# A change to a kernel

A Trainium2 kernel in raw Bass. Each change is traced through the code before it is run; then its result is given, and at the end why.

## The inputs

From the reference program:

~~~python
D_MODEL = 1024
BATCH = 1
SEQ = 256
DEPTH = 2
CONV_CH = 512
CONV_K = 3
GLA_HEADS = 4
GLA_DK = 64
GLA_DV = 128
GLA_KW = GLA_HEADS * GLA_DK
GLA_VW = GLA_HEADS * GLA_DV
GLA_RANK = 16
GLA_TAU = 16.0
GLA_CHUNK = 64
N_BRANCH = 2
IN_SIZES = (CONV_CH, CONV_CH, CONV_CH, GLA_KW, GLA_KW, GLA_VW, GLA_VW, GLA_RANK, D_MODEL, D_MODEL)
IN_COLS = 3 * CONV_CH + 2 * GLA_KW + 2 * GLA_VW + GLA_RANK + 2 * D_MODEL
D_FF = 2816
N_EXPERTS = 8
TOP_K = 2
D_FF_EXPERT = 3584
N_DENSE = (DEPTH + 1) // 2
N_MOE = DEPTH // 2
EPS = 1e-6
kernel_name = "hybrid_conv_gla_moe_block"
_drawn_inputs = setup_inputs
def setup_inputs(seed: int = 0) -> dict:
    key = jax.random.key(seed)
    ks = jax.random.split(key, 24)
    f32 = jnp.float32
    def nrm(k, shape, fan_in):
        return jax.random.normal(k, shape, f32) * (fan_in ** -0.5)
    def gain(k, shape):
        return 1.0 + 0.02 * jax.random.normal(k, shape, f32)
    return {
        "x": jax.random.normal(ks[0], (BATCH, SEQ, D_MODEL), f32),
        "ln1_g": gain(ks[1], (DEPTH, D_MODEL)),
        "w_in": nrm(ks[2], (DEPTH, D_MODEL, IN_COLS), D_MODEL),
        "w_a2": nrm(ks[3], (DEPTH, GLA_RANK, GLA_KW), GLA_RANK),
        "b_a": 0.1 * jax.random.normal(ks[4], (DEPTH, GLA_KW), f32),
        "conv_w": nrm(ks[5], (DEPTH, CONV_K, CONV_CH), CONV_K),
        "gla_norm_g": gain(ks[6], (DEPTH, GLA_DV)),
        "w_branch": nrm(ks[7], (DEPTH, N_BRANCH, CONV_CH, D_MODEL), CONV_CH),
        "w_out": nrm(ks[8], (DEPTH, D_MODEL, D_MODEL), D_MODEL),
        "ln2_g": gain(ks[9], (DEPTH, D_MODEL)),
        "ffn_w_gate": nrm(ks[10], (N_DENSE, D_MODEL, D_FF), D_MODEL),
        "ffn_w_up": nrm(ks[11], (N_DENSE, D_MODEL, D_FF), D_MODEL),
        "ffn_w_down": nrm(ks[12], (N_DENSE, D_FF, D_MODEL), D_FF),
        "w_router": nrm(ks[13], (N_MOE, D_MODEL, N_EXPERTS), D_MODEL),
        "moe_w_gate": nrm(ks[14], (N_MOE, N_EXPERTS, D_MODEL, D_FF_EXPERT), D_MODEL),
        "moe_w_up": nrm(ks[15], (N_MOE, N_EXPERTS, D_MODEL, D_FF_EXPERT), D_MODEL),
        "moe_w_down": nrm(ks[16], (N_MOE, N_EXPERTS, D_FF_EXPERT, D_MODEL), D_FF_EXPERT),
        "final_g": gain(ks[17], (D_MODEL,)),
    }
def setup_inputs(seed=0):
    import zlib
    import numpy as np
    out = dict(_drawn_inputs(seed))
    spreads = {}
    factors = {}
    for name, (base, spread) in spreads.items():
        noise = np.random.default_rng([zlib.crc32(name.encode()), seed]).standard_normal(out[name].shape)
        drawn = base * np.exp(spread * noise) if base else spread * noise
        out[name] = __import__('jax').numpy.asarray(drawn.astype(out[name].dtype))
    for name, factor in factors.items():
        out[name] = (out[name] * factor).astype(out[name].dtype)
    return out
~~~

## The kernel

This version passes the check below. Parts that the changes do not touch are left out, as marked.

~~~python
from contextlib import ExitStack
import numpy as np
import concourse.bass as bass
from concourse import mybir
F32 = mybir.dt.float32
F32R = mybir.dt.float32r
I32 = mybir.dt.int32
F16 = mybir.dt.float16
ALU = mybir.AluOpType
ACT = mybir.ActivationFunctionType
AX = mybir.AxisListType
P = 128
D = 1024
SEQ = 256
TB = SEQ // P
KT = D // P
# ... lines 17 to 22 left out
DV = 128
# ... lines 24 to 28 left out
L = 64
NCH = SEQ // L
FF = 2816
# ... lines 32 to 40 left out
H = 6
# ... lines 42 to 55 left out
UNIT_NAMES = (["alow"] + [w[0] for w in WIN[2:]] + [f"ya{n}" for n in range(4)] + [f"yb{n}" for n in range(4)]
              + [f"wo{n}" for n in range(4)])
UNIT = {name: n for n, name in enumerate(UNIT_NAMES)}
UNIT_BANK = {"v0": 4, "v1": 5, **{name: n % 4 for n, name in enumerate(UNIT_NAMES)}}
# ... lines 60 to 62 left out
STEPS = FF // 256
# ... lines 64 to 97 left out
K_ID, K_PW = 0, 128
# ... lines 99 to 125 left out
def trunk(nc, x_d, ln1_d, w_in_d, w_al_d, w_a2_d, small_d, gla_g_d, w_br_d, w_out_d, ln2_d, fg_d, fu_d, fd_d,
          w_r_d, eg_d, eu_d, ed_d, fin_d, const_d, out_d):
    with ExitStack() as ctx:
        def sb(name, shape, dt=F32):
            return ctx.enter_context(nc.sbuf_tensor(name, shape, dt))
        def sem(name):
            return ctx.enter_context(nc.semaphore(name))
        bank = [ctx.enter_context(nc.psum_tensor(f"bank{n}", [P, 512], F32)) for n in range(8)]
# ... lines 134 to 144 left out
        xt_hi = sb("xt_hi", [P, KT, SEQ], F32R)
        xt_lo = sb("xt_lo", [P, KT, SEQ], F32R)
# ... lines 147 to 149 left out
        fh_hi, fh_lo = (area[:, n * 1024:(n + 1) * 1024].rearrange("p (s k t) -> p s k t", s=2, k=2) for n in (0, 1))
# ... lines 151 to 186 left out
        al_raw = carve(3072, DEPTH, KT, RANK)
        one_row = carve(3072 + DEPTH * KT * RANK, P)[0:1, :]
        al = carve(10248, SEQ)
        KEPT = WORK - 4096
        assert KEPT >= max(R * CHUNK, 12808)
        hn = carve(KEPT, TB, D)
        gate = carve(KEPT, 2, KT, SEQ)
        sg = carve(KEPT + 2048, 512)
        hf = carve(KEPT + 2560, 2, 512)
        rt = carve(KEPT + 3584, 512)
        lt = hf[0:NE, 0, 0:SEQ]
        ex = carve(WORK_SLOTS * CHUNK, GROUPS, KT, 32)
# ... lines 199 to 226 left out
        ident = const[:, K_ID:K_ID + P]
        ones = const[:, K_ONE:K_ONE + P]
        params_in = sem("params_in")
        base_in, mix_in = sem("base_in"), sem("mix_in")
        x_in = [sem("x_in0"), sem("x_in1")]
        gain_in, gain_spread = sem("gain_in"), sem("gain_spread")
        al_in, al_hi, al_lo, al_full = (sem(n) for n in ("al_in", "al_hi", "al_lo", "al_full"))
        raw_in = [sem(f"raw_in{n}") for n in range(R)]
        moe_in = [sem(f"moe_in{n}") for n in range(RING)]
        half_used = sem("half_used")
        hi_done, lo_done, piece_used = sem("hi_done"), sem("lo_done"), sem("piece_used")
        turned = sem("turned")
        y_full = sem("y_full")
        x_new = sem("x_new")
        sq_done, hn_done = sem("sq_done"), sem("hn_done")
        sq_half, ms_done, rs_done, oms_done, ors_done = (
            sem(n) for n in ("sq_half", "ms_done", "rs_done", "oms_done", "ors_done"))
        th_done, tl_done = sem("th_done"), sem("tl_done")
        dve_step, act_step, pool_step = sem("dve_step"), sem("act_step"), sem("pool_step")
        al_done, z_full, z_read, abs_done, log_done, b_done = (sem(n) for n in (
            "al_done", "z_full", "z_read", "abs_done", "log_done", "b_done"))
        q_done, k_done, v_done, xc_done, silu_done, gate_done, gs_done = (sem(n) for n in (
            "q_done", "k_done", "v_done", "xc_done", "silu_done", "gate_done", "gs_done"))
        eb_done, expo_done, exp_done, qk_done, kd_made, qi_done = (sem(n) for n in (
            "eb_done", "expo_done", "exp_done", "qk_done", "kd_made", "qi_done"))
        kdt_full, kdt_done, inc_full, st_done, sc_full, sc_done, o_full, o_sq, yb_done = (sem(n) for n in (
            "kdt_full", "kdt_done", "inc_full", "st_done", "sc_full", "sc_done", "o_full", "o_sq", "yb_done"))
        o_part = sem("o_part")
# ... lines 255 to 260 stand in the diff
                             "rank_full", "routed", "init_done"))
        rank_read, lt_done = sem("rank_read"), sem("lt_done")
        perm_done, gather_full, ex_done, pt_done = (sem(n) for n in (
            "perm_done", "gather_full", "ex_done", "pt_done"))
        keys_turned, keys_copied = sem("keys_turned"), sem("keys_copied")
        hn_out, keys_out, keys_in, rows_sum, rows_done, fetch_in = (sem(n) for n in (
            "hn_out", "keys_out", "keys_in", "rows_sum", "rows_done", "fetch_in"))
        esg_done, ehf_done, eh_done = (sem(n) for n in ("esg_done", "ehf_done", "eh_done"))
        ey_h, ey_l, scat_full, scat_done = (sem(n) for n in (
            "ey_h", "ey_l", "scat_full", "scat_done"))
        stored = sem("stored")
        def turns(ap, parts=2):
# ... lines 273 to 278 stand in the diff
            return ap.rearrange("p m (b a) -> p m b a", b=2)
        def later(ap, size):
            return ap.rearrange("p (n s m) -> p n s m", s=2, m=size)[:, :, 1, :]
        def unit_read(l, name):
            kind, n = (name, 0) if name in ("alow", "q", "k") else (name[:2], int(name[2:]))
            if name in ("alow", "q", "k"):
                return {"alow": al_done, "q": q_done, "k": k_done}[name], l + 1
            if kind in ("xc", "gc", "gb", "go"):
                return {"xc": xc_done, "gc": gc_done, "gb": ya_made, "go": silu_done}[kind], 2 * l + n + 1
            if kind in ("ga", "gr"):
                return gate_done, 8 * l + 4 * (kind == "gr") + n + 1
            return {"ya": pa_done, "yb": pb_done}[kind], 4 * l + n + 1
        NORM_TURNED = [N_TURNED * (n // 2) + 6 * (n % 2) for n in range(4)]
        block = ctx.enter_context(nc.Block())
        @block.sync
        def _(sp):
            def load(c, src, wait=None):
                if wait is not None:
                    sp.wait_ge(lo_done, wait)
                elif c >= R:
                    sp.wait_ge(lo_done, 2 * (c - R) + 2)
# ... lines 300 to 309 left out
            load(0, rows(w_in_d[0], 0, KT, WIN[0][1], 256))
            sp.dma_start(x[:, 1, :], x_d[0, P:2 * P, :]).then_inc(x_in[1], 16)
            load(1, rows(w_in_d[0], 0, KT, WIN[1][1], 256))
            for l in range(DEPTH):
                c = MIX_BASE[l] // 2
                for n, (_, col) in enumerate(WIN):
                    if l == 0 and n < 2:
                        continue
                    load(c + n, rows(w_in_d[l], 0, KT, col, 256))
# ... lines 319 to 328 left out
                if l == 0:
                    c = FFN_BASE // 2
                    load(c, rows(fg_d[0], 0, KT, 0, 256))
                    load(c + 1, rows(fu_d[0], 0, KT, 0, 256))
                    with sp.Fori(0, (STEPS - 1) // 2) as r:
# ... lines 334 to 342 left out
                    load(c + 3 * STEPS - 1, rows(fd_d[0], 2 * (STEPS - 1), 2, 0, D))
                    load_gain(2, ln1_d[1])
            def load_item(i, e, free):
                def put(n, size, src):
                    free(n)
# ... lines 348 to 353 left out
                for s in range(ESTEPS):
                    for w, first in ((eg_d, G_AT[s]), (eu_d, U_AT[s])):
                        for k in range(KT):
# ... lines 357 to 361 left out
            def free_main(i, n):
# ... lines 363 to 365 left out
                elif m < RING:
                    sp.wait_ge(lo_done, 2 * (MOE_BASE // 2 - R + m - WORK_SLOTS) + 2)
# ... lines 368 to 382 left out
            for n in range(2 * TB):
                t, cols = n // 2, slice(512 * (n % 2), 512 * (n % 2) + 512)
                sp.wait_ge(hn_done, 4 * 4 + n + 1)
                sp.dma_start(out_d[0, t * P:(t + 1) * P, cols], hn[:, t, cols]).then_inc(stored, 16)
            sp.wait_ge(stored, 16 * 2 * TB)
        @block.scalar
        def _(act):
# ... lines 390 to 395 left out
            def split(q, turn=None, used=None):
                c = q // 2
                if q % 2 == 0:
                    act.wait_ge(raw_in[c % R], 16 * (c // R + 1) if turn is None else turn)
                if used is not None:
                    act.wait_ge(piece_used, used)
                elif q >= H:
                    act.wait_ge(piece_used, q - H + 1)
                src = raw(c % R, q % 2 * PIECE, PIECE)
                nc.scalar.copy(w_hi[:, q % H, :], src).then_inc(hi_done, 1)
            def until(q):
                while cur[0] < min(q, MOE_BASE):
                    n = cur[0]
                    split(n)
                    cur[0] += 1
            def full(l, name):
                act.wait_ge(piece_used, MIX_BASE[l] + UNIT_PIECES[name])
                return bank[UNIT_BANK[name]]
            def norm_squares(n, parts, done=0):
                for p in parts:
# ... lines 416 to 421 left out
                    cols = slice(512 * (p % 2), 512 * (p % 2) + 512)
# ... lines 423 to 430 left out
            for l in range(DEPTH):
# ... lines 432 to 434 left out
                if l == 0:
                    norm_squares(0, (0, 1))
                    until(1)
                    norm_transposed(0, (0,))
                    until(2)
                    norm_transposed(0, (1,))
                    until(3)
                    norm_squares(0, (2, 3))
                    until(4)
                    act.wait_ge(al_in, 16)
                    nc.scalar.copy(al_both[:, :, :, 0:RANK], al_raw).then_inc(al_hi, 1)
                    norm_transposed(0, (2, 3))
                    until(H)
                else:
                    norm_squares(2, range(4))
                    norm_transposed(2, (0, 1))
                    until(base + H)
                    norm_transposed(2, (2, 3))
                def value(n, l=l):
                    src = full(l, f"v{n}")
                    nc.scalar.copy(halves(v[:, :, 256 * n:256 * n + 256]), unturned(src[:, :], TB)).then_inc(v_done, 1)
# ... lines 456 to 466 left out
                nc.scalar.mul(halves(qT[:, :, :]), unturned(src[:, :], HP), DK ** -0.5).then_inc(q_done, 1)
                after(3)
                src = full(l, "k")
                nc.scalar.copy(halves(kT[:, :, :]), unturned(src[:, :], HP)).then_inc(k_done, 1)
                for n in range(2):
                    after(4 + n)
                    src = full(l, f"xc{n}")
                    nc.scalar.copy(halves(cv[:, 2 * n:2 * n + 2, :]), unturned(src[:, :], 2)).then_inc(xc_done, 1)
# ... lines 475 to 480 left out
                nc.scalar.copy(ya_hi[:, :, :], cv[:, :, :]).then_inc(ya_h, 1)
                for n in range(2):
                    after(10 + n)
                    src = full(l, f"go{n}")
                    nc.scalar.activation(halves(gs[:, :, 256 * n:256 * n + 256]), unturned(src[:, :], TB), ACT.Silu
                                         ).then_inc(silu_done, 1)
                for n in range(8):
                    after(12 + n)
                    if n == 1:
                        act.wait_ge(kdt_full, l + 1)
                        nc.scalar.copy(kd[:, :, :, :], bank[7][:, :].rearrange("p (b h n) -> p b h n", b=TB, h=HP)
# ... lines 492 to 494 left out
                    nc.scalar.activation(halves(gate[:, n // 4, 2 * (n % 4):2 * (n % 4) + 2, :]),
                                         unturned(src[:, :], 2), ACT.Sigmoid).then_inc(gate_done, 1)
# ... lines 497 to 503 left out
                for n in range(2):
                    act.wait_ge(turned, N_TURNED * l + 4 + n + 1)
                    nc.scalar.copy(yb_hi[:, 2 * n:2 * n + 2, :],
                                   bank[4 + n][:, :].rearrange("p (b t) -> p b t", b=2)).then_inc(yt_h, 1)
                for n in range(2):
                    after(22 + n)
                    for m in range(2):
                        act.wait_ge(mg_made, 4 * l + 2 * n + m + 1)
                        kk = 4 * n + 2 * m
                        nc.scalar.copy(xt_hi[:, kk:kk + 2, :], gate[:, 1, kk:kk + 2, :]).then_inc(mg_h, 1)
                until(base + MIX_PIECES + H - 4)
                norm_squares(2 * l + 1, (0, 1))
                until(base + MIX_PIECES + H - 3)
                norm_squares(2 * l + 1, (2,))
                norm_transposed(2 * l + 1, (0,))
                norm_squares(2 * l + 1, (3,))
                norm_transposed(2 * l + 1, (1, 2, 3))
                until(base + MIX_PIECES + H)
                if l == 0:
# ... lines 523 to 534 stand in the diff
                            def loop_split(lo, hi, first=first):
                                for n in range(lo, hi):
                                    q = first + H + n
                                    split(q, turn=16 * r + 16 * (q // 2 // R + 1), used=12 * r + q - H + 1)
                            loop_split(0, 2)
                            act.wait_ge(piece_used, 12 * r + first + 2)
                            nc.scalar.activation(sg[:, :], bank[0][:, :], ACT.Silu).then_inc(sg_done, 1)
                            loop_split(2, 4)
                            act.wait_ge(hf_done, 2 * r + s + 2)
                            nc.scalar.copy(fh_hi[:, 1 - s, :, :],
                                           hf[:, 1 - s, :].rearrange("p (k t) -> p k t", k=2)).then_inc(fh_h, 1)
                            loop_split(4, 6)
                    cur[0] = q0 + 4 + 6 * (STEPS - 1) + H
                    until(q0 + FFN_PIECES + H - 2)
            act.wait_ge(dif_done, 1)
            nc.scalar.activation(rt[:, 64:66], rt[:, 66:68], ACT.Exp).then_inc(pex_done, 1)
            def output_split(used):
                act.wait_ge(half_used, used)
                nc.scalar.copy(ys_hi[:, 0:512], bank[6][:, :]).then_inc(ey_h, 1)
                nc.scalar.copy(ys_hi[:, 512:768], bank[7][:, 0:256]).then_inc(ey_h, 1)
            act.wait_ge(routed, 1)
            n_items = act.value_load(items[0:1, 0:1], min_val=NE, max_val=MAX_ITEMS)
            with act.Fori(0, n_items) as i:
                def gate_silu(s):
                    act.wait_ge(half_used, ITEM * i + G_AT[s] + KT + 1)
                    if s:
                        act.wait_ge(eh_done, ESTEPS * i + s)
                    for g in range(GROUPS):
                        nc.scalar.activation(by_row(msg[:, g, :]), by_pair(bank[g]), ACT.Silu).then_inc(esg_done, 1)
# ... lines 564 to 569 left out
        def _(dve):
# ... lines 571 to 576 left out
            def split(q, done=None):
                dve.wait_ge(hi_done, q + 1 if done is None else done)
                src = raw(q // 2 % R, q % 2 * PIECE, PIECE)
                nc.vector.tensor_tensor(w_lo[:, q % H, :], src, w_hi[:, q % H, :].bitcast(F32),
                                        ALU.subtract).then_inc(lo_done, 1)
            def until(q):
                while cur[0] < min(q, MOE_BASE):
                    n = cur[0]
                    split(n)
                    cur[0] += 1
            def full(l, name):
                dve.wait_ge(piece_used, MIX_BASE[l] + UNIT_PIECES[name])
                return bank[UNIT_BANK[name]]
            def first_square(n, t):
                dve.wait_ge(sq_done, 4 * n + 2 * t + 1)
                nc.vector.tensor_scalar(ms[:, t:t + 1], ss[:, 2 * t:2 * t + 1], 1.0 / D, EPS, ALU.mult, ALU.add
                                        ).then_inc(sq_half, 1)
            def mean_square(n, t):
                dve.wait_ge(sq_half, 2 * n + t + 1)
                dve.wait_ge(sq_done, 4 * n + 2 * t + 2)
                nc.vector.scalar_tensor_tensor(out=ms[:, t:t + 1], in0=ss[:, 2 * t + 1:2 * t + 2], scalar=1.0 / D,
                                               in1=ms[:, t:t + 1], op0=ALU.mult, op1=ALU.add).then_inc(ms_done, 1)
            def scaled(n, p):
                t, cols = p // 2, slice(512 * (p % 2), 512 * (p % 2) + 512)
# ... lines 601 to 606 left out
                else:
                    if p == 0:
                        dve.wait_ge(gain_in, 16 * (n + 1))
                    g = gain[:, cols]
                if n == 3:
                    for q in (2 * (p % 2), 2 * (p % 2) + 1):
                        def quarter(ap, q=q):
                            return ap.rearrange("p (j q r) -> p j q r", q=QUARTERS, r=32)[:, :, q, :]
                        ins = nc.vector.scalar_tensor_tensor(
                            out=hn[:, t, q * QW:(q + 1) * QW].rearrange("p (j r) -> p j r", r=32),
                            in0=quarter(x[:, t, :]), scalar=rs[:, t:t + 1], in1=quarter(gain[:, :]),
                            op0=ALU.mult, op1=ALU.mult)
                    ins.then_inc(hn_done, 1)
                    return
                nc.vector.scalar_tensor_tensor(out=hn[:, t, cols], in0=x[:, t, cols], scalar=rs[:, t:t + 1],
                                               in1=g, op0=ALU.mult, op1=ALU.mult
                                               ).then_inc(hn_done, 1)
            def turned_low(n, m):
                dve.wait_ge(th_done, 4 * n + m + 1)
                kk, own_t = 4 * (m % 2), slice(m // 2 * P, (m // 2 + 1) * P)
                nc.vector.tensor_tensor(xt_lo[:, kk:kk + 4, own_t],
                                        bank[4 * (n % 2) + m][:, :].rearrange("p (k t) -> p k t", k=4),
                                        xt_hi[:, kk:kk + 4, own_t].bitcast(F32), ALU.subtract
                                        ).then_inc(tl_done, 1)
            def residual_add(p, src, n):
                t, cols = p // 2, slice(512 * (p % 2), 512 * (p % 2) + 512)
                own_x = x[:, t, cols].rearrange("p (b a) -> p b a", b=2)
                nc.vector.tensor_tensor(own_x, own_x, unturned(src[:, :])[:, 0, :, :], ALU.add).then_inc(x_new, 1)
# ... lines 635 to 639 left out
            for l in range(DEPTH):
# ... lines 641 to 645 left out
                if l == 0:
# ... lines 647 to 661 left out
                    nc.vector.tensor_tensor(al_both[:, :, :, RANK:2 * RANK], al_raw, al_both[:, :, :, 0:RANK].bitcast(F32),
                                            ALU.subtract).then_inc(al_lo, 1)
# ... lines 664 to 666 left out
                else:
                    def add_ffn(p):
                        if p < 3:
                            dve.wait_ge(y_full, 1 + (1, 1, 2)[p])
                        else:
                            dve.wait_ge(piece_used, FFN_BASE + FFN_PIECES)
# ... lines 673 to 691 left out
                nc.vector.tensor_copy(al[0:2 * RANK, :].rearrange("p (b a) -> p b a", b=2),
                                      unturned(bank[UNIT_BANK["alow"]][0:2 * RANK, 0:SEQ])[:, 0, :, :]).then_inc(al_done, 1)
# ... lines 694 to 701 left out
                nc.vector.scalar_tensor_tensor(out=la[:, :, :], in0=zz[:, :, :], scalar=-1.0, in1=zz[:, :, :],
                                               op0=ALU.mult, op1=ALU.max).then_inc(abs_done, 1)
# ... lines 704 to 714 left out
                for n in range(2):
# ... lines 716 to 718 left out
                    nc.vector.tensor_tensor(halves(u[:, 2 * n:2 * n + 2, 2:SEQ + 2]), unturned(src[:, :], 2),
                                            halves(cv[:, 2 * n:2 * n + 2, :]), ALU.mult).then_inc(gc_done, 1)
# ... lines 721 to 730 left out
                def scores(batch):
# ... lines 732 to 750 left out
                    dve.sem_inc(sc_done, 1)
                for n in range(2):
# ... lines 753 to 755 left out
                    nc.vector.tensor_tensor(turned_cv, unturned(src[:, :], 2), turned_cv, ALU.mult).then_inc(ya_made, 1)
# ... lines 757 to 775 left out
                dve.sem_inc(st_done, 1)
# ... lines 777 to 780 left out
                for t in range(TB):
                    dve.wait_ge(o_sq, TB * l + t + 1)
                    nc.vector.tensor_scalar(oss[:, t, :], oss[:, t, :], 1.0 / DV, EPS, ALU.mult, ALU.add
# ... lines 784 to 787 left out
                    for h in range(HEADS):
                        cols = slice(h * DV, (h + 1) * DV)
                        ins = nc.vector.scalar_tensor_tensor(out=yb[:, t, cols], in0=bank[6 + t][:, cols],
                                                             scalar=ors[:, t, h:h + 1], in1=gs[:, t, cols],
                                                             op0=ALU.mult, op1=ALU.mult)
                    ins.then_inc(yb_done, 1)
                def branch_a(n):
                    for m in range(2):
# ... lines 796 to 799 left out
                        half_gate = halves(gate[:, 0, kk:kk + 2, :])
                        nc.vector.tensor_tensor(half_gate, half_gate, unturned(src[:, :], 2), ALU.mult).then_inc(pa_done, 1)
                after(20)
                branch_a(0)
                for n in range(2):
                    dve.wait_ge(yt_h, 2 * l + n + 1)
                    nc.vector.tensor_tensor(yb_lo[:, 2 * n:2 * n + 2, :],
                                            bank[4 + n][:, :].rearrange("p (b t) -> p b t", b=2),
                                            yb_hi[:, 2 * n:2 * n + 2, :].bitcast(F32), ALU.subtract).then_inc(yt_l, 1)
                after(21)
                branch_a(1)
                for n in range(2):
                    for m in range(2):
# ... lines 813 to 815 left out
                        half_gate = halves(gate[:, 1, kk:kk + 2, :])
                        nc.vector.tensor_tensor(half_gate, half_gate, unturned(src[:, :], 2), ALU.mult).then_inc(pb_done, 1)
                    until(base + 2 * (22 + n) + 1 + H)
# ... lines 819 to 825 left out
                    until(base + 2 * (22 + n) + 2 + H)
                    for m in range(2):
                        kk = 4 * n + 2 * m
                        dve.wait_ge(mg_h, 4 * l + 2 * n + m + 1)
                        nc.vector.tensor_tensor(xt_lo[:, kk:kk + 2, :], gate[:, 1, kk:kk + 2, :],
                                                xt_hi[:, kk:kk + 2, :].bitcast(F32), ALU.subtract).then_inc(mg_l, 1)
                until(base + MIX_PIECES + H - 4)
                def add_mixer(p, l=l):
                    t, half = p // 2, p % 2
                    if t == 0:
                        dve.wait_ge(y_full, 3 * l + 1)
                    else:
                        dve.wait_ge(piece_used, MIX_BASE[l] + MIX_PIECES - 2 + 2 * half)
                    residual_add(p, bank[UNIT_BANK[f"wo{2 * half + t}"]], 2 * l + 1)
# ... lines 840 to 847 left out
                until(base + MIX_PIECES + H - 3)
# ... lines 849 to 852 left out
                turned_low(n, 1)
                scaled(n, 2)
                scaled(n, 3)
                turned_low(n, 2)
                turned_low(n, 3)
                if l == 0:
                    until(base + MIX_PIECES + H)
                    def hidden(count, s, used):
                        dve.wait_ge(sg_done, count)
                        dve.wait_ge(piece_used, used)
                        nc.vector.tensor_tensor(hf[:, s, :], sg[:, :], bank[1][:, :], ALU.mult).then_inc(hf_done, 1)
                        dve.wait_ge(fh_h, count)
                        nc.vector.tensor_tensor(fh_lo[:, s, :, :], hf[:, s, :].rearrange("p (k t) -> p k t", k=2),
                                                fh_hi[:, s, :, :].bitcast(F32), ALU.subtract).then_inc(fh_l, 1)
                    dve.wait_ge(wr_h, 1)
# ... lines 868 to 875 stand in the diff
                            for n in range(4):
                                split(q + n, done=12 * r + q + n + 1)
                            hidden(2 * r + s + 2, 1 - s, 12 * r + q0 + 8 + 6 * s)
                            for n in range(4, 6):
                                split(q + n, done=12 * r + q + n + 1)
                    cur[0] = q0 + 4 + 6 * (STEPS - 1) + H
                    until(q0 + FFN_PIECES + H - 2)
            def r2(at):
                return rt[:, at:at + TB]
            def r8(at):
                return rt[:, at:at + TB * NE].rearrange("p (b e) -> p b e", b=TB)
            lg, one1, one2, tmp = r8(0), r8(16), r8(32), r8(48)
            m1, m2, k1, pex, dif, p1, p2 = r2(68), r2(70), r2(72), r2(64), r2(66), r2(74), r2(76)
            mask, over, run, cnt = r8(80), rt[:, 96:112], rt[:, 112:128], rt[:, 128:136]
            sel = rt[:, 136:136 + EXTRA * LV * NE].rearrange("p (n e) -> p n e", n=EXTRA)
# ... lines 891 to 895 left out
            nc.vector.tensor_copy(lt.rearrange("p (b a) -> p b a", b=2), unturned(bank[0][0:NE, 0:SEQ])[:, 0, :, :]
# ... lines 897 to 899 left out
            def pick(logits, best, one):
                step(nc.vector.tensor_reduce(best, logits, AX.X, ALU.max))
                for t in range(TB):
                    ins = nc.vector.scalar_tensor_tensor(out=tmp[:, t, :], in0=logits[:, t, :], scalar=best[:, t:t + 1],
                                                         in1=rev, op0=ALU.is_equal, op1=ALU.mult)
# ... lines 905 to 910 left out
            step(nc.vector.scalar_tensor_tensor(out=lg, in0=one1, scalar=-3.0e38, in1=lg, op0=ALU.mult, op1=ALU.add))
            pick(lg, m2, one2)
            nc.vector.tensor_tensor(dif, m2, m1, ALU.subtract).then_inc(dif_done, 1)
# ... lines 914 to 916 left out
            nc.vector.scalar_tensor_tensor(out=keys[:, :, 0:NE],
                                           in0=bank[5][:, 0:TB * NE].rearrange("p (b e) -> p b e", b=TB),
                                           scalar=1.0, in1=mask, op0=ALU.add, op1=ALU.mult).then_inc(rank_read, 1)
# ... lines 920 to 927 left out
            step(nc.vector.tensor_tensor_scan(run, const[:, K_ONE:K_ONE + LV * NE], over, 0.0, ALU.mult, ALU.add))
            nc.vector.tensor_copy(fitems[:, 1:1 + NE], const[:, K_EID:K_EID + NE])
            nc.vector.tensor_scalar(fitems[:, 0:1], run[:, LV * NE - 1:LV * NE], float(NE), None, ALU.add)
            for n in range(EXTRA):
                ins = nc.vector.scalar_tensor_tensor(out=sel[:, n, :], in0=run, scalar=float(n + 1), in1=over,
                                                     op0=ALU.is_equal, op1=ALU.mult)
            step(ins)
            step(nc.vector.tensor_reduce(deep, sel[:, :, NE:LV * NE], AX.X, ALU.add))
            def picked(pairs):
                for n, (src, _) in enumerate(pairs):
                    ins = nc.vector.tensor_tensor(prod[:, n, :, :].rearrange("p n (v e) -> p (n v) e", e=NE),
                                                  sel.rearrange("p n (v e) -> p (n v) e", e=NE),
                                                  src.unsqueeze(1).to_broadcast([P, EXTRA * LV, NE]), ALU.mult)
# ... lines 941 to 946 left out
            for t in range(TB):
                ins = nc.vector.scalar_tensor_tensor(out=keys[:, t, NE:NE + EXTRA], in0=deep, scalar=-float(SLOTS),
                                                     in1=keys[:, t, NE:NE + EXTRA], op0=ALU.mult, op1=ALU.add)
# ... lines 950 to 976 left out
            def residual(n, count, i):
                t, half = n // 2, n % 2
                dve.wait_ge(scat_full, count + 1)
                for q in (2 * half, 2 * half + 1):
                    cols = slice(256 * q, 256 * q + 256)
# ... lines 982 to 1004 left out
            with dve.Fori(0, n_items) as i:
                def hidden(s):
                    dve.wait_ge(half_used, ITEM * i + U_AT[s] + KT + 1)
                    done = GROUPS * ESTEPS * i + GROUPS * s
                    for g in range(GROUPS):
                        dve.wait_ge(esg_done, done + g + 1)
                        h = by_row(msg[:, g, :])
                        nc.vector.tensor_tensor(h, h, by_pair(bank[3 + g]), ALU.mult).then_inc(ehf_done, 1)
                    dve.wait_ge(ehf_done, done + GROUPS)
                    nc.vector.transpose(eh[s].rearrange("p g n s -> p (g n s)"), msg.rearrange("p g n -> p (g n)")
                                        ).then_inc(eh_done, 1)
# ... lines 1016 to 1036 left out
        def _(pool):
# ... lines 1038 to 1048 left out
            for l in range(DEPTH):
# ... lines 1050 to 1061 left out
                for h in range(HP):
# ... lines 1063 to 1080 left out
                    nc.gpsimd.tensor_tensor(kdT[:, h, :], kT[:, h, :], exd[:, NL, :], ALU.mult).then_inc(kd_made, 1)
                    if h == 0:
                        pool.wait_ge(eb_done, l + 1)
                        nc.gpsimd.tensor_tensor(qiT[:, :, :], qT[:, :, :], eb[:, :, :], ALU.mult).then_inc(qi_done, 1)
# ... lines 1085 to 1125 left out
        def _(pe):
            def mm(out, lhs, rhs, first=False, last=False):
                return nc.tensor.matmul(out, lhs, rhs, start=first, stop=last, skip_group_check=True)
            def mm3(out, sta, mov, first=False, last=False):
                mm(out, sta[0], mov[0], first)
                mm(out, sta[0], mov[1])
                return mm(out, sta[1], mov[0], False, last)
            def piece(q, done=None):
                pe.wait_ge(lo_done, q + 1 if done is None else done)
                return w_hi[:, q % H, :], w_lo[:, q % H, :]
            def pair(p, f):
                return f(p[0]), f(p[1])
            def claim(l, name):
# ... lines 1139 to 1141 left out
                else:
                    pe.wait_ge(tl_done, 8 * l + n + 1)
                return bank[n % 4]
            def transposes(n, t, j):
                pe.wait_ge(hn_done, 4 * n + 2 * t + j + 1)
                for k in range(4):
                    kk = 4 * j + k
                    ins = nc.tensor.transpose(bank[4 * (n % 2) + 2 * t + j][:, k * P:(k + 1) * P],
                                              hn[:, t, kk * P:(kk + 1) * P], ident)
                ins.then_inc(turned, 1)
            def channels(out, q0, blocks=2, counts=(None, None), ready=None):
                for half in range(2):
                    w = piece(q0 + half, counts[half])
                    w = pair(w, lambda a: a.rearrange("p (k n) -> p k n", k=4))
                    for k in range(4):
                        kk = 4 * half + k
                        if ready is not None and kk % 4 == 0:
                            pe.wait_ge(tl_done, ready + 3 + kk // 4)
                        for b in range(blocks):
                            ins = mm3(out[:, b * SEQ:(b + 1) * SEQ],
                                      pair(w, lambda a: a[:, k, b * P:(b + 1) * P]),
                                      (turns(xt_hi[:, kk, :]), turns(xt_lo[:, kk, :])),
                                      kk == 0 and b == 0, kk == KT - 1 and b == blocks - 1)
                    ins.then_inc(piece_used, 1)
            def tokens(out, q0):
                for half in range(2):
# ... lines 1168 to 1174 left out
                    ins.then_inc(piece_used, 1)
            def keep_warm(count, out=bank[7]):
                for _ in range(count):
                    mm(out[:, :], zeros[:, :], zeros[:, 0:1].to_broadcast([P, 512]), True, True)
            def value_pass(q0, n, half, t, ready):
                pe.wait_ge(tl_done, ready + 2 * t + half + 1)
# ... lines 1181 to 1186 left out
                if t == TB - 1:
                    ins.then_inc(piece_used, 1)
            def low_rank(out, l):
                pe.wait_ge(al_lo, 1)
                pe.wait_ge(tl_done, 8 * l + 4)
# ... lines 1192 to 1205 left out
            for l in range(DEPTH):
# ... lines 1207 to 1240 left out
                def scores(batch):
# ... lines 1242 to 1247 left out
                    for m in range(first, min(first + 4, NL + 1)):
                        for c in range(NCH):
                            for a in range(2):
                                rows = slice(a * DK, (a + 1) * DK)
                                cols = slice(c * L, (c + 1) * L)
# ... lines 1253 to 1297 left out
                for t in range(TB):
                    for head in range(HEADS):
                        for c in range(2):
                            rows = slice(c * L, (c + 1) * L)
                            cols = slice(head * DV, (head + 1) * DV)
                            ins = mm(bank[6 + t][rows, cols], sc[rows, t, head, :], v[rows, t, cols], head == 0)
                ins.then_inc(o_part, 1)
                for a in range(2):
                    pe.wait_ge(o_part, 2 * l + a + 1)
                    krows = slice(a * DK, (a + 1) * DK)
# ... lines 1308 to 1318 left out
                def branch(q0, y, first, names, l=l):
                    outs = [claim(l, name) for name in names]
                    for half in range(2):
                        w = pair(piece(q0 + half), lambda a: a.rearrange("p (k n) -> p k n", k=2))
                        for k in range(2):
                            kk = 2 * half + k
                            if first is not None and k == 0:
                                pe.wait_ge(yt_l, first + half + 1)
                            for b in range(4):
                                ins = mm3(outs[b // 2][:, b % 2 * SEQ:(b % 2 + 1) * SEQ],
                                          pair(w, lambda a: a[:, k, b * P:(b + 1) * P]),
                                          (turns(y[0][:, kk, :]), turns(y[1][:, kk, :])), kk == 0 and b % 2 == 0,
                                          kk == CB - 1 and b % 2 == 1)
                        ins.then_inc(piece_used, 1)
# ... lines 1333 to 1335 left out
                def y_transposed(l=l):
                    for n in range(2):
                        for t in range(TB):
                            pe.wait_ge(yb_done, TB * l + t + 1)
                        for k in range(2):
                            for t in range(TB):
                                kk = 2 * n + k
                                ins = nc.tensor.transpose(bank[4 + n][:, (2 * k + t) * P:(2 * k + t + 1) * P],
                                                          yb[:, t, kk * P:(kk + 1) * P], ident)
# ... lines 1345 to 1351 left out
                def out_piece(kh, half, s, t, l=l, q=q):
                    w = pair(piece(q + 4 * kh + 2 * half + s), lambda a: a.rearrange("p (k n) -> p k n", k=2))
                    pe.wait_ge(mg_l, 4 * l + 2 * kh + s + 1)
                    for k in range(2):
                        kk = 4 * kh + 2 * s + k
                        ins = mm3(outs[2 * half + t][:, :],
                                  (xt_hi[:, kk, t * P:(t + 1) * P], xt_lo[:, kk, t * P:(t + 1) * P]),
                                  pair(w, lambda a: turns(a[:, k, :])), kk == 0, kk == KT - 1)
                    return ins
                for half in range(2):
                    for t in range(TB):
                        outs[2 * half + t] = claim(l, f"wo{2 * half + t}")
                    for s in range(2):
                        for t in range(TB):
                            ins = out_piece(0, half, s, t)
                        ins.then_inc(piece_used, 1)
                for t in range(TB):
                    for half in range(2):
                        for s in range(2):
                            if (t, half, s) == (1, 1, 1):
                                transposes(2 * l + 1, 0, 0)
                            ins = out_piece(1, half, s, t)
                            if t == TB - 1:
                                ins.then_inc(piece_used, 1)
# ... lines 1376 to 1391 stand in the diff
                    def down_part(w, s, k, t, half, last=False):
                        return mm3(bank[4 + 2 * t + half][:, :],
                                   (own(fh_hi[:, s, k, :], t), own(fh_lo[:, s, k, :], t)),
                                   pair(w, lambda a: turns(a[:, 512 * half:512 * half + 512])), False, last)
                    def down(q, s, counts, count):
                        pe.wait_ge(fh_l, count)
                        for k in range(2):
                            w = piece(q + k, done=counts[k])
                            for t in range(TB):
# ... lines 1401 to 1412 stand in the diff
                            up(q, counts, 2 * r + s + 1)
                            down(q + 4, s, counts[4:], 2 * r + s + 1)
                    pe.wait_ge(fh_l, STEPS)
                    w = [piece(q0 + FFN_PIECES - 2 + k) for k in range(2)]
                    for t in range(TB):
                        for half in range(2):
                            for k in range(2):
                                ins = down_part(w[k], 0, k, t, half, k == 1)
                                if (t, half) == (1, 1):
                                    ins.then_inc(piece_used, 1)
                            if (t, half) in ((0, 1), (1, 0)):
                                ins.then_inc(y_full, 1)
            pe.wait_ge(wr_l, 1)
            for k in range(KT):
                if k % 4 == 0:
                    pe.wait_ge(tl_done, 12 + 3 + k // 4)
                ins = mm3(bank[0][0:NE, 0:SEQ], (wr_hi[:, k, :], wr_lo[:, k, :]),
                          (turns(xt_hi[:, k, :]), turns(xt_lo[:, k, :])),
                          k == 0, k == KT - 1)
            ins.then_inc(lg_full, 1)
            pe.wait_ge(lt_done, 1)
            for t in range(TB):
                ins = nc.tensor.transpose(bank[1][:, t * NE:(t + 1) * NE], lt[:, t * P:(t + 1) * P], ident[0:NE, 0:NE])
            ins.then_inc(lg_full, 1)
            keep_warm(12)
# ... lines 1438 to 1446 left out
            def gather():
                for g in range(GROUPS):
                    cols = slice(g % 2 * 256, (g % 2 + 1) * 256)
                    for t in range(TB):
                        for q in range(4):
                            ins = mm(bank[g // 2][32 * q:32 * q + 32, cols],
# ... lines 1453 to 1456 left out
            def scatter(ys_count):
                pe.wait_ge(ey_l, ys_count)
                pe.wait_ge(pt_done, ys_count - 1)
                for t in range(TB):
                    for ys in (ys_hi, ys_lo):
                        for g in range(GROUPS):
                            at = (g * TB + t) * P
                            for q in range(4):
                                rows = slice(32 * q, 32 * q + 32)
                                ins = mm(bank[4 + q][:, 256 * t:256 * t + 256], perm_t[rows, at:at + P],
                                         ys[rows, 256 * g:256 * g + 256],
                                         t == 0 and ys is ys_hi and g == 0, ys is ys_lo and g == GROUPS - 1)
# ... lines 1469 to 1482 left out
            def wide_unit(i, first_bank, at, ks):
                for kk in ks:
                    w = landed(i, at + kk, WIDTH).rearrange("p (n q r) -> p n q r", n=DOWN, q=4)
                    for g in range(GROUPS):
                        for q in range(4):
                            ins = mm(bank[first_bank + g][32 * q:32 * q + 32, 0:BLOCKS * 32], ex[:, g, kk, :],
                                     w[:, :, q, :], kk == 0, kk == KT - 1)
                    ins.then_inc(half_used, 1)
            def expert_down(i, s):
                for n in range(DOWN):
                    w = landed(i, D_AT[s] + n, PAIR * D).rearrange("p (c d) -> p c d", c=PAIR)
                    for c in range(PAIR):
                        first = s == 0 and n == 0 and c == 0
                        last = s == ESTEPS - 1 and n == DOWN - 1 and c == PAIR - 1
                        for g in range(GROUPS):
                            cols = slice(g % 2 * 256, (g % 2 + 1) * 256)
# ... lines 1499 to 1558 left out
~~~

## The check

Each version is built for the chip and then run in the instruction-level simulator with its race detector on. The run must end, and the outputs must be finite and agree with the reference within bounds. A version can fail by a data race, a semaphore race, a deadlock, NaN or inf, wrong values, a read of memory that it has not written, or a refusal by the build. The simulator fills memory that was never written with NaN and refuses most reads of bytes that still belong to an earlier tile. The race detector takes semaphore waits and drains, with what follows from them, as order. Queue order serves between TensorE's matmuls and transposes, except in the row-tile case below; on another engine it does not order a compute instruction's write after an earlier compute instruction's read, whatever the distance. It also counts as data races, when nothing orders them, two engines on one PSUM bank and 32-partition quadrant, reads included; two matmuls from different row tiles of one tiling mode into one bank and quadrant; and two Pool instructions in which different Q7 cores both read or both write the same 16 partitions, the cores being counted from each operand's start partition. A wait on an engine's compute instruction covers its earlier compute instructions. Most reads of SBUF or PSUM bytes last written under another tensor's name are refused, padding included.

## Change 1, to the kernel above

~~~diff
--- before.py
+++ after.py
@@ -255,6 +255,8 @@
         gc_done, pa_done, pb_done = sem("gc_done"), sem("pa_done"), sem("pb_done")
         ya_made, ya_h, ya_l, yt_h, yt_l, mg_made, mg_h, mg_l = (sem(n) for n in (
             "ya_made", "ya_h", "ya_l", "yt_h", "yt_l", "mg_made", "mg_h", "mg_l"))
+        first_gate, first_up, first_sg, first_hf, first_turned = (sem(n) for n in (
+            "first_gate", "first_up", "first_sg", "first_hf", "first_turned"))
         sg_done, hf_done, fh_h, fh_l = (sem(n) for n in ("sg_done", "hf_done", "fh_h", "fh_l"))
         wr_h, wr_l, lg_full, dif_done, pex_done, mask_done, rank_full, routed, init_done = (
             sem(n) for n in ("wr_h", "wr_l", "lg_full", "dif_done", "pex_done", "mask_done",
@@ -273,6 +275,9 @@
             return ap.rearrange("p (b a) -> p a b", b=parts)
         def unturned(ap, blocks=1):
             return ap.rearrange("p (m a b) -> p m b a", m=blocks, b=2)
+        def by_block(ap):
+            return ap.rearrange("p k (a b) -> p k b a", b=TB)
+        FIRST_BANK = [3, 2]
         def own(ap, t):
             return ap.rearrange("p (a b) -> p a b", b=TB)[:, :, t]
         def halves(ap):
@@ -523,12 +528,17 @@
                     act.wait_ge(params_in, 48)
                     nc.scalar.copy(wr_hi[:, :, :], wr_raw[:, :, :]).then_inc(wr_h, 1)
                     q0 = FFN_BASE
-                    until(q0 + 2 + H)
-                    act.wait_ge(piece_used, q0 + 2)
-                    nc.scalar.activation(sg[:, :], bank[0][:, :], ACT.Silu).then_inc(sg_done, 1)
-                    until(q0 + 4 + H)
-                    act.wait_ge(hf_done, 1)
-                    nc.scalar.copy(fh_hi[:, 0, :, :], hf[:, 0, :].rearrange("p (k t) -> p k t", k=2)).then_inc(fh_h, 1)
+                    for t in range(TB):
+                        if t == 0:
+                            act.wait_ge(first_gate, 1)
+                        else:
+                            act.wait_ge(piece_used, q0 + 2)
+                        nc.scalar.activation(halves(sg[:, 256 * t:256 * t + 256].unsqueeze(1)),
+                                             unturned(bank[FIRST_BANK[t]][:, 0:256]), ACT.Silu).then_inc(first_sg, 1)
+                        until(q0 + 2 * t + 2 + H)
+                    act.wait_ge(first_turned, 1)
+                    nc.scalar.copy(by_block(fh_hi[:, 0, :, :]),
+                                   bank[3][:, :].rearrange("p (k t a) -> p k t a", k=2, t=TB)).then_inc(fh_h, 1)
                     with act.Fori(0, (STEPS - 1) // 2) as r:
                         for s in range(2):
                             first = q0 + 4 + 6 * s
@@ -868,8 +878,23 @@
                     nc.vector.tensor_tensor(wr_lo[:, :, :], wr_raw[:, :, :], wr_hi[:, :, :].bitcast(F32), ALU.subtract
                                             ).then_inc(wr_l, 1)
                     q0 = FFN_BASE
-                    until(q0 + 4 + H)
-                    hidden(1, 0, q0 + 4)
+                    for t in range(TB):
+                        dve.wait_ge(first_sg, t + 1)
+                        if t == 0:
+                            dve.wait_ge(first_up, 1)
+                        else:
+                            dve.wait_ge(piece_used, q0 + 4)
+                        cols = slice(256 * t, 256 * t + 256)
+                        nc.vector.tensor_tensor(halves(hf[:, 0:1, cols]), halves(sg[:, cols].unsqueeze(1)),
+                                                unturned(bank[FIRST_BANK[t]][:, 256:512]), ALU.mult).then_inc(first_hf, 1)
+                        until(q0 + 2 * t + 2 + H)
+                    dve.wait_ge(first_hf, TB)
+                    dve.wait_ge(fh_h, 1)
+                    nc.vector.tensor_tensor(by_block(fh_lo[:, 0, :, :]),
+                                            bank[3][:, :].rearrange("p (k t a) -> p k t a", k=2, t=TB),
+                                            by_block(fh_hi[:, 0, :, :].bitcast(F32)), ALU.subtract).then_inc(fh_l, 1)
+                    dve.sem_inc(sg_done, 1)
+                    dve.sem_inc(hf_done, 1)
                     with dve.Fori(0, (STEPS - 1) // 2) as r:
                         for s in range(2):
                             q = q0 + 4 + 6 * s + H
@@ -1376,16 +1401,35 @@
                     if t == 0:
                         ins.then_inc(y_full, 1)
                 transposes(2 * l + 1, 0, 1)
-                keep_warm(8, bank[UNIT_BANK["wo0"]])
-                transposes(2 * l + 1, 1, 0)
-                transposes(2 * l + 1, 1, 1)
-                keep_warm(4, bank[UNIT_BANK["wo0"]])
+                if l:
+                    keep_warm(8, bank[UNIT_BANK["wo0"]])
+                    transposes(2 * l + 1, 1, 0)
+                    transposes(2 * l + 1, 1, 1)
+                    keep_warm(4, bank[UNIT_BANK["wo0"]])
+                else:
+                    keep_warm(3, bank[UNIT_BANK["wo2"]])
                 if l == 0:
                     q0 = FFN_BASE
-                    def up(q, counts, free, ready=None):
+                    def first_pass(t, u):
+                        for half in range(2):
+                            pe.wait_ge(tl_done, 4 + 2 * t + half + 1)
+                            w = pair(piece(q0 + 2 * u + half), lambda a: a.rearrange("p (k n) -> p k n", k=4))
+                            for k in range(4):
+                                kk = 4 * half + k
+                                ins = mm3(bank[FIRST_BANK[t]][:, 256 * u:256 * u + 256],
+                                          (xt_hi[:, kk, t * P:(t + 1) * P], xt_lo[:, kk, t * P:(t + 1) * P]),
+                                          pair(w, lambda a: turns(a[:, k, :])), kk == 0 and u == 0, kk == KT - 1 and u == 1)
+                            if t == TB - 1:
+                                ins.then_inc(piece_used, 1)
+                        if t == 0:
+                            ins.then_inc((first_gate, first_up)[u], 1)
+                        pe.wait_ge(lo_done, q0 + 2 * u + 2)
+                    def up(q, counts, free, between=None):
                         if free is not None:
                             pe.wait_ge(sg_done, free)
-                        channels(bank[0], q, counts=counts[0:2], ready=ready)
+                        channels(bank[0], q, counts=counts[0:2])
+                        if between is not None:
+                            between()
                         if free is not None:
                             pe.wait_ge(hf_done, free)
                         channels(bank[1], q + 2, counts=counts[2:4])
@@ -1401,12 +1445,30 @@
                                 for half in range(2):
                                     ins = down_part(w, s, k, t, half)
                             ins.then_inc(piece_used, 1)
-                    up(q0, (None,) * 4, None, ready=4)
+                    def first_hidden_turned():
+                        pe.wait_ge(first_hf, TB)
+                        for k in range(2):
+                            for t in range(TB):
+                                ins = nc.tensor.transpose(bank[3][:, (2 * k + t) * P:(2 * k + t + 1) * P],
+                                                          hf[:, 0, 256 * t + k * P:256 * t + (k + 1) * P], ident)
+                        ins.then_inc(first_turned, 1)
+                    first_pass(0, 0)
+                    transposes(1, 1, 0)
+                    transposes(1, 1, 1)
+                    first_pass(0, 1)
+                    first_pass(1, 0)
+                    first_pass(1, 1)
                     pe.wait_ge(init_done, 1)
                     pe.wait_ge(tl_done, 8)
                     for n in range(4):
                         mm(bank[4 + n][:, :], zeros[:, :], zeros[:, 0:1].to_broadcast([P, 512]), True)
-                    with pe.Fori(0, (STEPS - 1) // 2) as r:
+                    q = q0 + 4
+                    up(q, (None,) * 4, None, first_hidden_turned)
+                    down(q + 4, 0, (None, None), 1)
+                    q = q0 + 10
+                    up(q, (None,) * 4, 2)
+                    down(q + 4, 1, (None, None), 2)
+                    with pe.Fori(1, (STEPS - 1) // 2) as r:
                         for s in range(2):
                             q = q0 + 4 + 6 * s
                             counts = [12 * r + q + n + 1 for n in range(6)]
~~~

### Trace

1. The diff, hunk by hunk.
- Hunk 1: new semaphores `first_gate`, `first_up`, `first_sg`, `first_hf`, `first_turned`.
- Hunk 2: view `by_block`; `FIRST_BANK = [3, 2]`.
- Hunk 3 (ScalarE): Silu per token block from `bank[3]`/`bank[2]` columns 0:256 into `sg`; `fh_hi[:, 0]` copied from `bank[3]`. The `sg_done` increment and the `hf_done` wait are removed.
- Hunk 4 (VectorE): `hf[:, 0]` = `sg` times columns 256:512 of the same banks; `fh_lo` from `bank[3]`; bare `sem_inc` of `sg_done` and `hf_done`.
- Hunk 5 (TensorE): layer 0 warm-up moves to `bank[UNIT_BANK["wo2"]]`; `first_pass(t, u)`; `up` gains `between`.
- Hunk 6 (TensorE): `first_hidden_turned` into `bank[3]`, four `first_pass` calls, trip r = 0 peeled, loop from 1.

2. Counts of `piece_used`. TB = 2, STEPS = 11. Only t = 1 increments: `first_pass(1, 0)` gives q0+1, q0+2, and `first_pass(1, 1)` gives q0+3, q0+4. The old `up(q0, ...)` also gave four, so the loop values stand. `first_gate` and `first_up` each reach 1 once.

3. Which TensorE instructions write the first banks? `first_pass` writes `bank[FIRST_BANK[t]][:, 256 * u:256 * u + 256]` over all 128 partitions, so all four quadrants.
- `first_pass(0, 0)`: bank 3, 0:256, its last matmul increments `first_gate`.
- `transposes(1, 1, 0)`, `transposes(1, 1, 1)`: banks 4+2+j = 6 and 7.
- `first_pass(0, 1)`: bank 3, 256:512.
- `first_pass(1, 0)`: bank 2, 0:256; `first_pass(1, 1)`: bank 2, 256:512.

4. Is ScalarE's t = 0 Silu ordered against `first_pass(0, 1)`? The Silu waits `act.wait_ge(first_gate, 1)` and reads bank 3, 0:256. It comes after `first_pass(0, 0)`. The matmuls of `first_pass(0, 1)` write the same bank, 256:512. TensorE waits between the two passes:
- `lo_done` q0+2, closing `first_pass(0, 0)`;
- `hn_done` 7 and 8 in the transposes (4·1 + 2·1 + j + 1);
- `tl_done` 5 and 6;
- `lo_done` q0+3 and q0+4 through `piece(q0 + 2 + half)`.
None names `first_sg`.

5. Does any of them follow from the Silu by another path? `lo_done` q0+4 comes from VectorE's `split(q0+3)`, which waits `hi_done` q0+4, from ScalarE's `split(q0+3)`. The count `FFN_BASE + FFN_PIECES` and the base naming put q0 at layer 0's `base + MIX_PIECES`; the line defining it is left out. ScalarE's `until(base + MIX_PIECES + H)` then splits up to piece q0+5 before the `if l == 0:` block, so `hi_done` q0+4 is posted ahead of the Silu in ScalarE's stream. VectorE's matching `until(base + MIX_PIECES + H)` also stands before its wait on `first_sg`. `hn_done` 7, 8 come from `scaled(n, 2)`, `scaled(n, 3)`, and `tl_done` 5, 6 from `turned_low(n, 0..1)`, all earlier on VectorE. So nothing puts the Silu before `first_pass(0, 1)`.

6. The other direction. Is the Silu after `first_pass(0, 1)`? Before it ScalarE runs `norm_transposed(1, (1, 2, 3))`, whose body is left out; it must follow `transposes(1, 1, 1)`, which TensorE issues before `first_pass(0, 1)`. Its `until(q0 + H)` ends at `split(q0+5)`, waiting `piece_used` q0, the mixer's last piece. Neither covers `first_up`. The Silu's read and the matmul writes of bank 3 are unordered. The columns are disjoint, but the Trainium skill, "PSUM — Partial Sum Buffer", states that two engines on one bank and quadrant collide even at different addresses, and the check counts this as a data race.

7. The same at t = 1. ScalarE waits `piece_used` q0+2, the end of `first_pass(1, 0)`, and reads bank 2, 0:256. TensorE goes on to `first_pass(1, 1)` in bank 2, 256:512, after `lo_done` q0+2..q0+4 and `tl_done` 7, 8, all satisfied already. Here no transposes lie between, so the matmuls run right as the Silu starts. A second bank conflict, and one that overlaps in time as well.

8. Written bits. `first` is `kk == 0 and u == 0`, so only the gate group clears the bank. The up group's first matmul finds its columns clear and overwrites, the idiom for disjoint columns. The transposes between go to banks 6 and 7 and leave bank 3's bits alone. The sums are right.

9. Earlier contents of banks 2 and 3. They serve the `wo` units by `n % 4`; the length of `WIN` is left out, so the mapping cannot be formed. `first_pass(0, 0)` waits `tl_done` 5, which follows `scaled` of block 0. Whether bank 3 holds a t = 1 output still awaiting `add_mixer` is not settled here; for `keep_warm(3, bank[UNIT_BANK["wo2"]])`, wo2 is t = 0, half 1, read before the `hn_done` 6 that `transposes(1, 0, 1)` waits on. That warm-up closes on `hn_done` 6.

10. VectorE multiplies. t = 0 waits `first_sg` 1 and `first_up` 1: bank 3 is finished and ScalarE's read is done. t = 1 waits `first_sg` 2 and `piece_used` q0+4. One PSUM input each, fp32. Both are ordered.

11. `first_hidden_turned` waits `first_hf` 2, which covers both multiplies and through `first_sg` both Silus, before overwriting bank 3. ScalarE copies after `first_turned`; VectorE reads bank 3 after `fh_h` 1. Layout: bank order (k, t, a), `by_block` writes position a·2+t, which `own(ap, t)` reads back.

12. Deadlock? The peeled `up` needs `lo_done` q0+5, q0+6, split before the block. `between` needs `first_hf` 2; ScalarE's `until(q0 + 2 + H)` after the first Silu needs `piece_used` q0+2, from `first_pass(1, 0)`, which needs nothing later. VectorE's t = 1 multiply precedes its `until(q0+4+H)`. `channels(bank[1], q0+6)` needs `lo_done` q0+8, from that first `until`. No cycle.

13. The bare `dve.sem_inc(sg_done, 1)` stands in for the removed first increment; ScalarE's loop Silu increments `sg_done` too, and `hidden` waits count 2, needing both. The peeled `up` passes `free=None`, so no wait on 1 remains. ScalarE's first loop write to `sg` follows `first_turned`, hence `first_hf` 2. These come later than step 6 in any case.

14. Weighing. The ScalarE read of bank 3 against `first_pass(0, 1)` (steps 4 to 6) has no ordering wait on any schedule, and bank 2 repeats it at t = 1 (step 7). No earlier build refusal or deadlock was found. The run is expected to stop on a PSUM bank data race at the first-step Silu.

Verdict before the run: it fails with a data race (chance of passing: 6 in 100).

### Result

The version failed with a data race.

~~~text
PsumBankConflict: PSUM bank conflict (core 0): Activation READ(bank3) and the earlier PE WRITE(bank3) both use PSUM bank 3, partitions 0-31, and nothing orders them: the earlier instruction is PE instruction #1515 and engine Activation is only synchronized with PE instructions through #1503.
Prior Instruction I-4974 :  PE Matmult out=[dt.float32@bank3_set+256:[[512, 128], [1, 256]]] in=[dt.float32r@w_hi_set+4864:[[6144, 128], [1, 128], [128, 2]], dt.float32r@xt_lo_set+768:[[2048, 128], [1, 128]]] start_tensor_calc=False stop_tensor_calc=False tile_size=(128, 128) tile_position=(0, 0) 
Current Instruction I-1556 : ACT Activation wait:S[first_gate]>=1 out=[dt.float32@mem_set+27144:[[29192, 128], [1, 256]]] in=[dt.float32@bank3_set:[[512, 128], [1, 2], [2, 128]], 0, 1, 0] func=ActivationFunctionType.Silu  update:S[first_sg]++1
~~~

## Trying a fix

Steps 4 to 6 found it: I-1556 is the t = 0 Silu on `first_gate`, and PE #1515 (`bank3_set+256`) lies in `first_pass(0, 1)`. Step 7's bank 2 twin needs the same cure: each up pass must wait for its block's `first_sg`, which keeps the early Silu.

~~~diff
--- before.py
+++ after.py
@@ -1412,4 +1412,6 @@
                     q0 = FFN_BASE
                     def first_pass(t, u):
+                        if u:
+                            pe.wait_ge(first_sg, t + 1)
                         for half in range(2):
                             pe.wait_ge(tl_done, 4 + 2 * t + half + 1)
~~~

Both up passes now start after the Silu that reads their bank, and the multiplies already follow the up passes. The new risk is a deadlock: the first Silu needs only the gate pass and transposes issued earlier, and the second needs `piece_used` q0+2 from `first_pass(1, 0)`, so no cycle appears. The second `first_sg` increment follows the first TensorE wait. What remains is a hidden fault in the peeled trip or the bare increments. Chance of passing: 82 in 100.

The patched version passed the check.

The run passed, so both up passes behind `first_sg` satisfy the check; the patched version was not run on a chip. The patch cures the fault and gives up the overlap of each Silu with its own block's up pass. The bank 2 wait was not tested alone. "Must wait" is too strong: separate banks would also serve. "Needs only the gate pass and transposes" is false: `params_in` 48 and `piece_used` q0 also precede that Silu. The argument against a deadlock also rests on the left-out body of `norm_transposed`; that the run ended bears it out.

## Why change 1 failed

The rule comes from the check and from the Trainium skill, "PSUM — Partial Sum Buffer": two engines on one bank and quadrant collide even at disjoint columns. If the accesses overlap on a chip, the error is raised and the read can return wrong data. Before the change, gate went to `bank[0]` and up to `bank[1]`, so the Silu could read while TensorE wrote the up product.

The trace in hindsight. Steps 4 to 6 decided it. The second conflict, step 7's, was not reached in the failing run; the patched version orders both. Step 5 took q0 = `base + MIX_PIECES` from naming, and step 6 assumed the left-out body of `norm_transposed`. Step 7's claim that the matmuls run right as the Silu starts is unsupported: `split(q0 + 7)` in ScalarE's `until(q0 + 2 + H)` waits for the same `piece_used` q0+2 and stands before that Silu. The missing order on bank 2 holds without it. Step 9's open doubt on bank 3 is settled for the check: the patched version keeps `first_pass(0, 0)` in bank 3 and the wo2 warm-up under the same waits.

To carry over. When a change packs two matmul outputs into disjoint columns of one PSUM bank and quadrant, check that every ScalarE or VectorE read of the first output is ordered by waits or drains against the matmuls that write the second; separate columns do not keep them apart. The same holds for any two engines on one bank and quadrant, two reads included.
